# A change to a kernel

A Trainium2 kernel in Tile. Each change is traced through the code before it is run; then its result is given, and at the end why.

## The inputs

From the reference program:

~~~python
D_MODEL = 1024
BATCH = 1
SEQ = 1024
DEPTH = 2
N_MIXERS = 2
CHUNK = 64
NORM_EPS = 1e-6
L2_EPS = 1e-6
GLA_HEADS = 4
GLA_KEY = D_MODEL // 2
GLA_VAL = D_MODEL
GLA_DK = GLA_KEY // GLA_HEADS
GLA_DV = GLA_VAL // GLA_HEADS
GLA_RANK = 16
GLA_TAU = 16.0
GLA_IN = 2 * GLA_KEY + 2 * GLA_VAL + GLA_RANK
GDN_HEAD_DIM = 128
GDN_QK_HEADS = D_MODEL // GDN_HEAD_DIM
GDN_V_HEADS = 2 * GDN_QK_HEADS
GDN_KEY = GDN_QK_HEADS * GDN_HEAD_DIM
GDN_VAL = GDN_V_HEADS * GDN_HEAD_DIM
GDN_CONV = 4
GDN_CONV_CH = 2 * GDN_KEY + GDN_VAL
GDN_IN = GDN_CONV_CH + GDN_VAL + 2 * GDN_V_HEADS
D_FF = -(-8 * D_MODEL // (3 * 256)) * 256
kernel_name = 'gla_gated_deltanet_interleaved_hybrid'
_drawn_inputs = setup_inputs
def setup_inputs(seed: int = 0) -> dict:
    key = jax.random.key(seed)
    ks = jax.random.split(key, 20)
    f32 = jnp.float32
    n_gla = (DEPTH + 1) // 2
    n_gdn = DEPTH // 2
    def dense(k, shape, fan_in):
        return jax.random.normal(k, shape, f32) * fan_in ** -0.5
    def gain(k, shape):
        return 1.0 + 0.01 * jax.random.normal(k, shape, f32)
    x = jax.random.normal(ks[0], (BATCH, SEQ, D_MODEL), f32)
    gla_w_in = dense(ks[1], (n_gla, D_MODEL, GLA_IN), D_MODEL)
    gla_w_gate_up = dense(ks[2], (n_gla, GLA_RANK, GLA_KEY), GLA_RANK)
    gla_b_gate = 0.1 * jax.random.normal(ks[3], (n_gla, GLA_KEY), f32)
    gla_norm_w = gain(ks[4], (n_gla, GLA_DV))
    gla_w_out = dense(ks[5], (n_gla, GLA_VAL, D_MODEL), GLA_VAL)
    gdn_w_in = dense(ks[6], (n_gdn, D_MODEL, GDN_IN), D_MODEL)
    gdn_conv_w = dense(ks[7], (n_gdn, GDN_CONV, GDN_CONV_CH), GDN_CONV)
    gdn_a_log = jnp.log(jax.random.uniform(ks[8], (n_gdn, GDN_V_HEADS), f32, 1.0, 16.0))
    dt = jnp.exp(jax.random.uniform(ks[9], (n_gdn, GDN_V_HEADS), f32,
                                    math.log(1e-3), math.log(1e-1)))
    gdn_dt_bias = dt + jnp.log(-jnp.expm1(-dt))
    gdn_norm_w = gain(ks[10], (n_gdn, GDN_HEAD_DIM))
    gdn_w_out = dense(ks[11], (n_gdn, GDN_VAL, D_MODEL), GDN_VAL)
    mix_norm_w = gain(ks[12], (DEPTH, D_MODEL))
    ffn_norm_w = gain(ks[13], (DEPTH, D_MODEL))
    ffn_w_gate_up = dense(ks[14], (DEPTH, D_MODEL, 2 * D_FF), D_MODEL)
    ffn_w_down = dense(ks[15], (DEPTH, D_FF, D_MODEL), D_FF)
    final_norm_w = gain(ks[16], (D_MODEL,))
    return {
        'x': x,
        'gla_w_in': gla_w_in, 'gla_w_gate_up': gla_w_gate_up, 'gla_b_gate': gla_b_gate,
        'gla_norm_w': gla_norm_w, 'gla_w_out': gla_w_out,
        'gdn_w_in': gdn_w_in, 'gdn_conv_w': gdn_conv_w, 'gdn_a_log': gdn_a_log,
        'gdn_dt_bias': gdn_dt_bias, 'gdn_norm_w': gdn_norm_w, 'gdn_w_out': gdn_w_out,
        'mix_norm_w': mix_norm_w, 'ffn_norm_w': ffn_norm_w,
        'ffn_w_gate_up': ffn_w_gate_up, 'ffn_w_down': ffn_w_down,
        'final_norm_w': final_norm_w,
    }
def setup_inputs(seed=0):
    import zlib
    import numpy as np
    out = dict(_drawn_inputs(seed))
    spreads = {}
    factors = {'gla_norm_w': 26.989,
     'gdn_norm_w': 63.866,
     'mix_norm_w': 3.57,
     'ffn_norm_w': 19.03,
     'final_norm_w': 32.664}
    for name, (base, spread) in spreads.items():
        noise = np.random.default_rng([zlib.crc32(name.encode()), seed]).standard_normal(out[name].shape)
        drawn = base * np.exp(spread * noise) if base else spread * noise
        out[name] = __import__('jax').numpy.asarray(drawn.astype(out[name].dtype))
    for name, factor in factors.items():
        out[name] = (out[name] * factor).astype(out[name].dtype)
    return out
~~~

## The kernel

This version passes the check below. Parts that the changes do not touch are left out, as marked.

~~~python
from contextlib import ExitStack
import numpy as np
import concourse.bass as bass
import concourse.tile as tile
from concourse import bass_utils, mybir
F32 = mybir.dt.float32
F32R = mybir.dt.float32r
I32 = mybir.dt.int32
AF = mybir.ActivationFunctionType
ALU = mybir.AluOpType
PSUM = bass.MemoryType.PSUM
AX = mybir.AxisListType
P = 128
D = 1024
T = 1024
HT = 512
KT = 8
DFF = 2816
EPS = 1e-6
C = 4
# ... lines 21 to 26 stand in the diff
    for h in LEVELS[1:]:
        same = (i[:, None] // (2 * h)) == (i[None, :] // (2 * h))
        parts.append(same & (i[:, None] % (2 * h) < h) & (i[None, :] % (2 * h) >= h))
    reset = np.ones((P, HT))
    reset[:, ::P] = 0
    parts.append(reset)
# ... lines 33 to 41 stand in the diff
        self.dr = ctx.enter_context(tc.tile_pool(name="spill", bufs=1, space=bass.MemoryType.DRAM))
        self.pd = ctx.enter_context(tc.tile_pool(name="pd", bufs=3, space=PSUM))
        self.pp = ctx.enter_context(tc.tile_pool(name="pp", bufs=2, space=PSUM))
        self.pq = ctx.enter_context(tc.tile_pool(name="pq", bufs=3, space=PSUM))
        self.openh(a["x"][0])
        cst = self.cp.tile([P, 2 * P], F32, name="cst")
        nc.sync.dma_start(cst, a["const"][:, 0:2 * P])
        self.ident, self.upper = cst[:, 0:P], cst[:, P:2 * P]
        self.ones = self.cp.tile([P, P], F32, name="ones")
        nc.vector.memset(self.ones, 1.0)
        mix = self.columns("mix", [(a["mix_norm_w"].rearrange("l (k c) -> (l k) c", c=P), 16)])
        self.mixw = [mix[:, 8 * l:8 * l + 8] for l in range(2)]
    def openh(self, src):
        self.hs = self.tc.tile_pool(name="res", bufs=1, side="right", reuse_waits="tile")
# ... lines 56 to 61 left out
    def weightpools(self, es):
        self.wr, self.ws, self.tp = (self.pool(es, *x) for x in (("wraw", 2), ("wsplit", 2), ("units", 2)))
    def mixer(self, stage, l, src, w_out):
        with ExitStack() as es:
            self.xp = self.pool(es, "xmix", 1)
# ... lines 67 to 77 stand in the diff
        nc = self.nc
        n = sum(r for _, r in srcs)
        col = self.cp.tile([P, n], F32, name=f"col_{name}")
        rows = self.cp.tile([P, P], F32, name="rows", tag="rows")
        at = 0
        for src, r in srcs:
            nc.sync.dma_start(rows[at:at + r, :], src)
            at += r
        ps = self.prepps()
# ... lines 87 to 89 left out
    def loadrest(self):
        nc, a = self.nc, self.a
        flat = lambda t: t.rearrange("l (k c) -> (l k) c", c=P)
        col = self.columns("rest", [(flat(a["gla_b_gate"]), 4), (flat(a["gla_norm_w"]), 2), (a["gdn_norm_w"], 1),
                                    (flat(a["ffn_norm_w"]), 16)])
        self.bgate, self.glaw, self.gdnw = col[:, 0:4], col[:, 4:6], col[:, 6:7]
        self.ffnw = [col[:, 7 + 8 * l:15 + 8 * l] for l in range(2)]
        self.conv = self.columns("conv", [(a["gdn_conv_w"][0].rearrange("s (k c) -> (s k) c", c=P), P)])
        g = self.cp.tile([P, P], F32, name="gtrows", tag="rows")
# ... lines 99 to 104 stand in the diff
        hi = self.ws.tile(shape, F32R, name="whi", tag="whi")
        lo = self.ws.tile(shape, F32R, name="wlo", tag="wlo")
        for sl, src in srcs:
            nc.sync.dma_start(raw[:, :, sl], src)
        nc.scalar.copy(hi, raw)
        nc.gpsimd.tensor_tensor(out=lo, in0=raw, in1=hi.bitcast(F32), op=ALU.subtract)
        return hi, lo
    def loadcols(self, w, cols):
        v = w.rearrange("(k p) c -> p k c", p=P)
        at, srcs = 0, []
        for s, n in cols:
            srcs.append((slice(at, at + n), v[:, :, s:s + n]))
            at += n
        return self.loadw(srcs, [P, KT, at])
    def lowproj(self, w, c0, n, xs):
        nc = self.nc
        raw = self.wr.tile([P, KT, n], F32, name="raw", tag="raw")
        w2 = self.ws.tile([P, KT, 2 * n], F32R, name="w2", tag="whi")
        nc.sync.dma_start(raw, w.rearrange("(k p) c -> p k c", p=P)[:, :, c0:c0 + n])
        hi = w2[:, :, 0:n]
        nc.scalar.copy(hi, raw)
        nc.gpsimd.tensor_tensor(out=w2[:, :, n:2 * n], in0=raw, in1=hi.bitcast(F32), op=ALU.subtract)
        pss = []
        for x in xs:
            ps = self.dps()
            for k in range(KT):
                for i in ((1, 0) if k else (0, 1)):
                    nc.tensor.matmul(ps[0:n if i else 2 * n, :], hi[:, k, :] if i else w2[:, k, :], x[i][:, k, :],
# ... lines 133 to 140 stand in the diff
    def chan(self, ps, w, c0, x, ks=range(KT)):
        for k in ks:
            self.mm3(ps, [t[:, k, c0:c0 + P] for t in w], [t[:, k, :] for t in x], k == 0, k == ks[-1],
# ... lines 144 to 148 left out
    def rsqrt(self, s, n):
        nc = self.nc
        i = self.sm.tile([P, n], F32, name="rs_i", tag=f"rs_i{n}")
        y = self.sm.tile([P, n], F32, name="rs_y", tag=f"rs_y{n}")
        t = self.sm.tile([P, n], F32, name="rs_t", tag=f"rs_t{n}")
        nc.vector.tensor_scalar(out=i.bitcast(I32), in0=s.bitcast(I32), scalar1=1, scalar2=None,
# ... lines 155 to 164 stand in the diff
        self.nc.vector.tensor_scalar(out=s, in0=ss, scalar1=1.0 / dim, scalar2=EPS, op0=ALU.mult, op1=ALU.add)
        return self.rsqrt(s, n)
    def split(self, hi, lo, ps, w):
        nc = self.nc
        nc.scalar.activation(hi, ps, AF.Copy, scale=w)
        nc.vector.scalar_tensor_tensor(out=lo, in0=ps, scalar=w, in1=hi.bitcast(F32), op0=ALU.mult,
                                       op1=ALU.subtract)
    def normx(self, half, w, pool, scratch, tag="jk"):
# ... lines 173 to 175 left out
        r = self.normr(half, lambda i: scratch.tile([P, HT], F32, name="jk", tag=tag, bufs=2))
        for k in range(KT):
            xn = scratch.tile([P, C, P], F32, name="xn", tag=tag, bufs=2)
            src = self.hh[half][:, :, k * P:(k + 1) * P]
# ... lines 180 to 186 left out
    def normr(self, half, junktile):
        nc = self.nc
        ss = self.sm.tile([P, 2, C], F32, name="nss", tag="nss")
        for t in range(C):
            for i in range(2):
                junk = junktile(i)
                src = self.hh[half][:, t, i * HT:(i + 1) * HT]
# ... lines 194 to 201 left out
    def project(self, w, c0, xs):
        w = self.loadcols(w, [(c0, P)])
        for half, x in enumerate(xs):
            ps = self.dps()
# ... lines 206 to 212 stand in the diff
        return [self.dr.tile([P, T], F32, name=f"act{f}", tag=f"act{f}", bufs=2) for f in range(n)]
    def dps(self):
        return self.pd.tile([P, 512], F32, name="pd", tag="pd")
    def prepps(self):
        return self.pp.tile([P, 512], F32, name="pp", tag="pp")
    def seqps(self):
        return self.pq.tile([P, 512], F32, name="pq", tag="pq")
    def gla(self, es):
        nc, a = self.nc, self.a
        w_in = a["gla_w_in"][0]
        V, S, G, TE = nc.vector, nc.scalar, nc.gpsimd, nc.tensor
        act = self.acts(8)
        if True:
            with ExitStack() as en:
                sc = self.pool(en, "normx", 1)
# ... lines 228 to 265 left out
            def late(hd, U):
                for half in range(2):
                    U[half]["r"] = self.tp.tile([P, 2, HT], F32, name="r", tag="sz", bufs=3)
                for i in range(2):
                    for half, ps in self.project(w_in, 2048 + hd * 256 + i * P, xs):
                        S.activation(U[half]["r"][:, i, :], ps, AF.Silu)
# ... lines 272 to 295 left out
                eg = mx.tile([P, HT], F32, name="eg", tag="eg", bufs=2)
# ... lines 297 to 303 left out
                kt = mx.tile([P, HT], F32, name="kt", tag="kt", bufs=2)
                S.copy(kt, ps)
                st = mx.tile([P, C, P], F32, name="st", tag="st", bufs=2)
# ... lines 307 to 358 left out
                    sq = mx.tile([P, 256], F32, name="sq", tag="sq")
# ... lines 360 to 369 left out
            U = [[{}, {}] for _ in range(4)]
# ... lines 371 to 391 left out
    def gdn(self, es):
        nc, a = self.nc, self.a
        w_in = a["gdn_w_in"][0]
        V, S, G, TE = nc.vector, nc.scalar, nc.gpsimd, nc.tensor
        NQ, B = 8, 32
        act = self.acts(16)
        if True:
            with ExitStack() as en:
# ... lines 400 to 407 stand in the diff
            nbx = cp.tile([P, B, B], F32, name="nbx")
            xix = cp.tile([P, 2, 8, B], F32, name="xix")
            tmpx = cp.tile([P, 80], F32, name="tmpx")
            two = cp.tile([2 * B, B], F32, name="two")
# ... lines 412 to 414 left out
            dtb = cp.tile([P, 16], F32, name="dtb")
            G.dma_start(ea, a["gdn_a_log"].to_broadcast([P, 16]))
            G.dma_start(dtb, a["gdn_dt_bias"].to_broadcast([P, 16]))
            S.activation(ea, ea, AF.Exp)
# ... lines 419 to 431 stand in the diff
                beta = tl("beta")
                S.activation(beta, ba[:, :, 0:16], AF.Exp, scale=-1.0)
                V.tensor_scalar(out=beta, in0=beta, scalar1=1.0, scalar2=None, op0=ALU.add)
                V.reciprocal(beta, beta)
# ... lines 436 to 448 left out
                V.scalar_tensor_tensor(out=p, in0=xa, scalar=0.0, in1=p, op0=ALU.max, op1=ALU.add)
                V.tensor_tensor(out=g, in0=p, in1=bc(ea), op=ALU.mult)
                V.tensor_scalar(out=g, in0=g, scalar1=-1.0, scalar2=None, op0=ALU.mult)
                ghi, glo = tl("ghi", F32R), tl("glo", F32R)
# ... lines 453 to 461 stand in the diff
                S.activation(flat(eg), ps[:, 0:P], AF.Exp)
# ... lines 463 to 560 stand in the diff
                xi = xix[:, half].rearrange("p m i -> p (m i)")
# ... lines 562 to 592 stand in the diff
                    nc.sync.dma_start(d2[:, :, :, b, :].rearrange("b p m i -> (b p) m i"), xi[b * B:(b + 1) * B])
# ... lines 594 to 632 stand in the diff
                    first = half == 0 and c == 0
                    hd = 2 * hq
                    if first:
# ... lines 636 to 643 stand in the diff
                            V.scalar_tensor_tensor(out=t, in0=pk[:, h2 * P:(h2 + 1) * P],
                                                   scalar=gt["neg"][:, half * C + c, hd + h2:hd + h2 + 1],
                                                   in1=r["vt"][:, h2, c, :], op0=ALU.mult, op1=ALU.add)
                            rt.append(t)
                        for h2 in range(2):
                            t = mx.tile([P, P], F32, name="ts", tag=f"ts{h2}")
# ... lines 650 to 666 stand in the diff
                            for h2 in range(2):
                                ssl = slice(h2 * P, (h2 + 1) * P)
                                V.scalar_tensor_tensor(out=st[:, ssl], in0=st[:, ssl],
# ... lines 670 to 682 stand in the diff
                            V.scalar_tensor_tensor(out=o[:, c, h2, :], in0=pso, scalar=rqc, in1=ts[h2],
# ... lines 684 to 736 stand in the diff
        self.act = self.acts(NT)
        x = self.normx(0, self.ffnw[l], self.xp, self.tp, "vch")
        w = self.a["ffn_w_gate_up"][l]
        self.part = {}
        for f in range(HEAD):
            pss = []
            for b in range(2):
                ws = self.loadcols(w, [(b * DFF + f * P, P)])
# ... lines 745 to 757 left out
    def prod(self, ps, a, b, first=True):
        n = a[0].shape[1]
        for k in range(n):
            self.mm3(ps, [t[:, k, :] for t in a], [t[:, k, :] for t in b], first and k == 0, k == n - 1,
                     skip_group_check=not first)
# ... lines 763 to 772 left out
    def pool(self, es, name, bufs, **kw):
        return es.enter_context(self.tc.tile_pool(name=name, bufs=bufs, reuse_waits="tile", **kw))
    def operand(self, pool, src, eng, tag="o"):
        hi, lo = (pool.tile(src.shape, F32R, name=tag + n, tag=tag + n) for n in ("hi", "lo"))
        self.nc.scalar.copy(hi, src)
        eng.tensor_tensor(out=lo, in0=src, in1=hi.bitcast(F32), op=ALU.subtract)
        return hi, lo
    def guweights(self, pool, l, f):
        w = self.a["ffn_w_gate_up"][l].rearrange("(k p) c -> p k c", p=P)
        raws = []
        for kh in range(2):
            raw = pool.tile([P, 4, 2, P], F32, name="raw", tag=f"raw{kh}")
# ... lines 785 to 789 left out
    def inputsums(self, l, B):
        nc = self.nc
        V, S, G = nc.vector, nc.scalar, nc.gpsimd
# ... lines 793 to 802 left out
            r = self.normr(1, lambda i: tm.tile([P, HT], F32, name="jk", tag="xn"))
# ... lines 804 to 848 left out
    def gateups(self, l, B):
        nc = self.nc
        V, S, G = nc.vector, nc.scalar, nc.gpsimd
# ... lines 852 to 889 left out
                nc.sync.dma_start(self.act[f][:, 0:HT], p1)
    def outs(self, w, act):
# ... lines 892 to 905 stand in the diff
                    nc.sync.dma_start(x[:, i, :], act[i][:, th * HT:(th + 1) * HT])
                x = self.operand(oo, x, G, "ox")
                for ch in range(2):
# ... lines 909 to 913 left out
    def downs(self, w, act, most=3):
        nc = self.nc
        V, S, G = nc.vector, nc.scalar, nc.gpsimd
# ... lines 917 to 938 left out
                def operand(eng, tag, src):
                    hi, lo = (whole(oo, F32R, tag + x, tag + x) for x in ("hi", "lo"))
                    S.copy(hi, src)
                    eng.tensor_tensor(out=lo, in0=src, in1=hi.bitcast(F32), op=ALU.subtract)
                    return hi, lo
# ... lines 944 to 973 left out
    def final(self, out):
        nc = self.nc
        with self.tc.tile_pool(name="fin", bufs=3) as p, self.tc.tile_pool(name="finc", bufs=1) as c:
# ... lines 977 to 1041 left out
~~~

## The check

Each version is built for the chip and then run in the instruction-level simulator with its race detector on. The run must end, and the outputs must be finite and agree with the reference within bounds. A version can fail by a data race, a semaphore race, a deadlock, NaN or inf, wrong values, a read of memory that it has not written, or a refusal by the build. The simulator fills memory that was never written with NaN and refuses most reads of bytes that still belong to an earlier tile. Tile gives a tile its slot at its first write; tiles of one tag take their slots in the order in which the code first writes them, while other ready work may be reordered; a deadlock over slots is found when the kernel is built.

## Change 1, to the kernel above

~~~diff
--- before.py
+++ after.py
@@ -21,6 +21,7 @@
 LEVELS = (64, 32, 16, 8, 4, 2, 1)
 NT = DFF // P
 HEAD = 3
+MASKED = -65536.0
 def shape_constants():
     i = np.arange(P)
     parts = [np.eye(P), i[:, None] <= i[None, :], i[:, None] > i[None, :]]
@@ -33,9 +34,38 @@
     return np.ascontiguousarray(np.concatenate([p.astype(np.float32) for p in parts], axis=1))
 NMASK = len(LEVELS) - 1
 NCONST = (3 + NMASK) * P + HT
+class Event:
+    at = None
+class Order:
+    def __init__(self):
+        self.clock = 0.0
+    def set(self, e, after=0.0):
+        e.at = self.clock + after
+    def run(self, strands, dense):
+        live = [[g, 0.0] for g in strands]
+        fill = [dense, 0.0]
+        def go(x):
+            r = x[1].at if isinstance(x[1], Event) else x[1]
+            if r is None or r > self.clock:
+                return False
+            v = next(x[0], "end")
+            if v == "end":
+                x[0] = None
+            else:
+                x[1] = v if isinstance(v, Event) else self.clock + (v or 0.0)
+            return True
+        while live or fill[0]:
+            if any(go(x) for x in live):
+                live = [x for x in live if x[0]]
+            elif not (fill[0] and go(fill)):
+                at = [x[1].at if isinstance(x[1], Event) else x[1] for x in live + [fill] if x[0]]
+                at = [t for t in at if t is not None]
+                assert at, "strands wait for one another"
+                self.clock = max(self.clock, min(at)) + 0.01
 class Trunk:
     def __init__(self, ctx, tc, a):
         self.ctx, self.tc, self.nc, self.a = ctx, tc, tc.nc, a
+        self.order = Order()
         nc = tc.nc
         self.cp = ctx.enter_context(tc.tile_pool(name="const", bufs=1))
         self.sm = ctx.enter_context(tc.tile_pool(name="small", bufs=2))
@@ -67,11 +97,11 @@
             self.weightpools(es)
             act = stage(es)
         self.openh(src)
+        self.outs(w_out, act[:4])
         self.xs = self.tc.tile_pool(name="xhalf", bufs=1, reuse_waits="tile")
         self.xp = self.xs.__enter__()
         with ExitStack() as es:
             self.weightpools(es)
-            self.outs(w_out, act[:4])
             self.downs(w_out[4 * P:], act[4:], 2)
             self.ffnhead(l)
     def columns(self, name, srcs):
@@ -99,6 +129,8 @@
         nc.sync.dma_start(g, a["const"][:, 2 * P:3 * P])
         self.gt = self.cp.tile([P, P], F32R, name="gt")
         nc.vector.tensor_copy(self.gt, g)
+        self.cut = self.cp.tile([P, P], F32R, name="cut")
+        nc.vector.tensor_scalar(out=self.cut, in0=self.ident, scalar1=MASKED, scalar2=None, op0=ALU.mult)
     def loadw(self, srcs, shape):
         nc = self.nc
         raw = self.wr.tile(shape, F32, name="raw", tag="raw")
@@ -133,8 +165,16 @@
                                      start=k == 0 and i == 0, stop=k == KT - 1 and i == 0)
             pss.append(ps)
         return pss
+    def mm(self, out, lhsT, rhs, start=True, stop=True, **kw):
+        n = int(np.prod(out.shape[1:]))
+        self.order.clock += n * 0.00044 + 0.003 if lhsT.dtype == F32R else max(n * 0.00169, 0.05) + 0.008
+        self.nc.tensor.matmul(out, lhsT, rhs, start=start, stop=stop, **kw)
+    def turn(self, ps, src):
+        for c in range(C):
+            self.order.clock += 0.11
+            self.nc.tensor.transpose(ps[:, c * P:(c + 1) * P], src(c), self.ident)
     def mm3(self, ps, lhs, rhs, first, last, **kw):
-        mm = self.nc.tensor.matmul
+        mm = self.mm
         mm(ps, lhs[0], rhs[0], start=first, stop=False, **kw)
         mm(ps, lhs[0], rhs[1], start=False, stop=False, **kw)
         mm(ps, lhs[1], rhs[0], start=False, stop=last, **kw)
@@ -155,10 +195,15 @@
                                 op0=ALU.logical_shift_right)
         nc.vector.tensor_scalar(out=y.bitcast(I32), in0=i.bitcast(I32), scalar1=-1, scalar2=0x5f3759df,
                                 op0=ALU.mult, op1=ALU.add)
-        for _ in range(3):
-            nc.vector.tensor_tensor(out=t, in0=y, in1=y, op=ALU.mult)
-            nc.vector.scalar_tensor_tensor(out=t, in0=t, scalar=-0.5, in1=s, op0=ALU.mult, op1=ALU.mult)
-            nc.vector.scalar_tensor_tensor(out=y, in0=t, scalar=1.5, in1=y, op0=ALU.add, op1=ALU.mult)
+        V = nc.vector
+        r = 0.375 ** 0.5
+        V.tensor_tensor(out=t, in0=y, in1=y, op=ALU.mult)
+        V.scalar_tensor_tensor(out=t, in0=t, scalar=r, in1=s, op0=ALU.mult, op1=ALU.mult)
+        V.scalar_tensor_tensor(out=t, in0=t, scalar=-1.25 / r, in1=t, op0=ALU.add, op1=ALU.mult)
+        V.scalar_tensor_tensor(out=y, in0=t, scalar=1.875, in1=y, op0=ALU.add, op1=ALU.mult)
+        V.tensor_tensor(out=t, in0=y, in1=y, op=ALU.mult)
+        V.scalar_tensor_tensor(out=t, in0=t, scalar=-0.5, in1=s, op0=ALU.mult, op1=ALU.mult)
+        V.scalar_tensor_tensor(out=y, in0=t, scalar=1.5, in1=y, op0=ALU.add, op1=ALU.mult)
         return y
     def rstd(self, ss, n, dim):
         s = self.sm.tile([P, n], F32, name="rs_s", tag=f"rs_s{n}")
@@ -206,7 +251,7 @@
             self.chan(ps, w, 0, x)
             yield half, ps
     def gateout(self, pool, ps, w, sz, dst):
-        y = pool.tile([P, HT], F32, name="y", tag="y", bufs=2)
+        y = pool.tile([P, HT], F32, name="y", tag="y")
         self.nc.vector.scalar_tensor_tensor(out=y, in0=ps, scalar=w, in1=sz, op0=ALU.mult, op1=ALU.mult)
         self.nc.sync.dma_start(dst, y)
     def acts(self, n):
@@ -400,8 +445,8 @@
                 sc = self.pool(en, "normx", 1)
                 xs = [self.normx(half, self.mixw[1], self.xp, sc) for half in range(2)]
             self.closeh()
+            cp = self.pool(es, "gdnc", 1, side="right")
             mx = self.pool(es, "gdnm", 1, side="right")
-            cp = self.pool(es, "gdnc", 1, side="right")
             dr = es.enter_context(self.tc.tile_pool(name="gdnd", bufs=2, space=bass.MemoryType.DRAM))
             xt = cp.tile([P, 8, P], F32, name="xt")
             G.memset(xt, 0.0)
@@ -419,13 +464,15 @@
             def bc(t):
                 return t.unsqueeze(1).to_broadcast([P, KT, 16])
             def gates():
+                pls = self.lowproj(w_in, 6 * D, B, xs)
+                yield 2.0
                 ps = self.prepps()
-                for half, pl in enumerate(self.lowproj(w_in, 6 * D, B, xs)):
+                for half, pl in enumerate(pls):
                     low = mx.tile([2 * B, HT], F32, name="low", tag="raw", bufs=2)
                     S.copy(low, pl[0:2 * B, :])
                     for t in range(C):
                         n = half * C + t
-                        TE.matmul(ps[:, n * B:(n + 1) * B], low[:, t * P:(t + 1) * P], two, start=True, stop=True)
+                        self.mm(ps[:, n * B:(n + 1) * B], low[:, t * P:(t + 1) * P], two)
                 ba = ps[:, 0:KT * B].rearrange("p (c n) -> p c n", n=B)
                 tl = lambda nm, dt=F32: cp.tile([P, KT, 16], dt, name=nm, tag=nm)
                 tmp6 = mx.tile([P, 6, KT, 16], F32, name="tmp6", tag="t4")
@@ -453,9 +500,10 @@
                 V.tensor_copy(ghi, g)
                 V.tensor_tensor(out=glo, in0=g, in1=ghi.bitcast(F32), op=ALU.subtract)
                 flat = lambda t: t.rearrange("p c h -> p (c h)")
+                yield 10.0
                 ps = self.prepps()
-                TE.matmul(ps[:, 0:P], self.upper, flat(g), start=True, stop=True)
-                TE.matmul(ps[:, P:2 * P], self.ones, flat(g), start=True, stop=True)
+                self.mm(ps[:, 0:P], self.upper, flat(g))
+                self.mm(ps[:, P:2 * P], self.ones, flat(g))
                 eg, neg, egl, egd = tl("egk"), tl("neg"), tl("egl"), tl("egd")
                 S.copy(flat(egd), ps[:, 0:P])
                 V.tensor_tensor(out=flat(egd), in0=ps[:, P:2 * P], in1=flat(egd), op=ALU.subtract)
@@ -463,98 +511,175 @@
                 S.activation(flat(egl), ps[:, P:2 * P], AF.Exp)
                 S.activation(egd, egd, AF.Exp)
                 V.tensor_scalar(out=neg, in0=eg, scalar1=-1.0, scalar2=None, op0=ALU.mult)
-                return dict(beta=beta, ghi=ghi, glo=glo, eg=eg, neg=neg, egl=egl, egd=egd)
-            def conv(ct, nm, U):
+                gt.update(beta=beta, ghi=ghi, glo=glo, eg=eg, neg=neg, egl=egl, egd=egd)
+                O.set(gated, 4.0)
+            O = self.order
+            events = lambda: [Event() for _ in range(2 * NQ)]
+            gated, keyed, valued, scored, solved, joined, turned, passed, posted = Event(), *(events() for _ in range(8))
+            gt = {}
+            U = [{} for _ in range(2 * NQ)]
+            def project(c0, free):
+                w = self.loadcols(w_in, [(c0, P)])
+                for half, x in enumerate(xs):
+                    if free[half]:
+                        yield free[half]
+                    ps = self.dps()
+                    for k in range(KT):
+                        self.mm3(ps, [t[:, k, :] for t in w], [t[:, k, :] for t in x], k == 0, k == KT - 1)
+                        yield
+                    yield half, ps
+            def feed(work, done):
+                for v in work:
+                    if isinstance(v, tuple):
+                        done(*v)
+                    else:
+                        yield v
+            def before(hq, ev, n):
+                return [ev[2 * (hq - n) + half] if hq >= n else None for half in range(2)]
+            def conv(ct, nm, hq, free, ev):
                 tap = lambda s: self.conv[:, s * 32 + ct:s * 32 + ct + 1]
-                last = None
-                for half, ps in self.project(w_in, ct * P, xs):
-                    U[half][nm] = out = self.tp.tile([P, HT], F32, name=nm, tag=nm[0], bufs=4)
+                raws = []
+                def done(half, ps):
+                    U[2 * hq + half][nm] = out = self.tp.tile([P, HT], F32, name=nm, tag=nm[0], bufs=4)
                     raw = mx.tile([P, HT + 3], F32, name="raw", tag="raw", bufs=2)
+                    raws.append(raw)
                     S.copy(raw[:, 3:], ps)
                     if half == 0:
                         G.memset(raw[:, 0:3], 0.0)
-                        last = raw
                     else:
-                        G.tensor_copy(raw[:, 0:3], last[:, HT:HT + 3])
+                        G.tensor_copy(raw[:, 0:3], raws[0][:, HT:HT + 3])
                     S.activation(out, ps, AF.Copy, scale=tap(3))
                     for s in range(3):
                         V.scalar_tensor_tensor(out=out, in0=raw[:, s:s + HT], scalar=tap(s), in1=out,
                                                op0=ALU.mult, op1=ALU.add)
                     S.activation(out, out, AF.Silu)
-            def late(hq, U):
-                for half in range(2):
-                    U[half]["z"] = self.tp.tile([P, 2, HT], F32, name="sz", tag="sz", bufs=3)
+                    if ev:
+                        O.set(ev[2 * hq + half], 9.0)
+                yield from feed(project(ct * P, free), done)
+            def late(hq):
+                def done(half, ps):
+                    u = U[2 * hq + half]
+                    if i == 0:
+                        u["z"] = self.tp.tile([P, 2, HT], F32, name="sz", tag="sz", bufs=2)
+                    S.activation(u["z"][:, i, :], ps, AF.Silu)
                 for i in range(2):
-                    for half, ps in self.project(w_in, 4 * D + hq * 256 + i * P, xs):
-                        S.activation(U[half]["z"][:, i, :], ps, AF.Silu)
+                    yield from feed(project(4 * D + hq * 256 + i * P, before(hq, posted, 1)), done)
+            def dense():
+                for hq in range(NQ):
+                    yield from conv(8 + hq, "k", hq, before(hq, passed, 2), None)
+                    if hq == 0:
+                        yield from gates()
+                    yield from conv(hq, "q", hq, before(hq, passed, 2), keyed)
+                    if hq:
+                        yield from late(hq - 1)
+                    yield from conv(16 + 2 * hq, "v0", hq, before(hq, turned, 1), None)
+                    yield from conv(17 + 2 * hq, "v1", hq, before(hq, turned, 1), valued)
+                yield from late(NQ - 1)
             def cview(t):
                 return t.rearrange("p (c i) -> p c i", c=C)
-            def prep(hq, half, u):
-                q, k = u["q"], u["k"]
-                r = u
-                hc = slice(half * C, (half + 1) * C)
-                sc = lambda nm, n: mx.tile([P, n, C], F32, name=nm, tag=nm, bufs=3)
-                pk, pq = self.prepps(), self.prepps()
-                for c in range(C):
-                    sl = slice(c * P, (c + 1) * P)
-                    TE.matmul(pk[:, sl], k[:, sl], k[:, sl], start=True, stop=True)
-                for c in range(C):
-                    sl = slice(c * P, (c + 1) * P)
-                    TE.transpose(pq[:, sl], q[:, sl], self.ident)
-                s8 = sc("s8", 2)
-                jk = mx.tile([P, 2, C, P // 2], F32, name="jk", tag="raw", bufs=2)
-                for c in range(C):
-                    sl = slice(c * P, (c + 1) * P)
-                    j0, j1 = (jk[:, i].rearrange("p c w -> p (c w)")[:, 0:P] for i in range(2))
-                    S.activation(j0, pq[:, sl], AF.Square, accum_out=s8[:, 0, c:c + 1])
-                    V.scalar_tensor_tensor(out=j1, in0=pk[:, sl], scalar=1.0, in1=self.ident, op0=ALU.mult,
-                                           op1=ALU.mult, accum_out=s8[:, 1, c:c + 1])
-                s8f = s8.rearrange("p a c -> p (a c)")
-                V.tensor_scalar(out=s8f, in0=s8f, scalar1=EPS, scalar2=None, op0=ALU.add)
-                rs = self.rsqrt(s8.rearrange("p a c -> p (a c)"), 2 * C)
-                rsq, rsk = rs[:, 0:C], rs[:, C:2 * C]
-                rq, sk = sc("rq", 1), sc("sk", 1)
-                V.tensor_scalar(out=rq[:, 0, :], in0=rsq, scalar1=P ** -0.5, scalar2=None, op0=ALU.mult)
-                V.tensor_tensor(out=sk[:, 0, :], in0=s8[:, 1, :], in1=rsk, op=ALU.mult)
-                hv = lambda t: t[:, hc, 2 * hq:2 * hq + 2].rearrange("p c h -> p h c")
-                b2, nb2, b2d, egq = sc("b2", 2), sc("nb2", 2), sc("b2d", 2), sc("egq", 2)
-                rb = lambda t: t.unsqueeze(1).to_broadcast([P, 2, C])
+            def norms(hq):
+                ps = self.prepps()
+                us = U[2 * hq:2 * hq + 2]
+                for half in range(2):
+                    for i, nm in enumerate("qk"):
+                        sq = mx.tile([P, C, P], F32, name="sq", tag="t2", bufs=2)
+                        S.activation(sq.rearrange("p c i -> p (c i)"), us[half][nm], AF.Square)
+                        yield 1.5
+                        for c in range(C):
+                            n = half * 8 + i * C + c
+                            self.mm(ps[:, n:n + 1], sq[:, c, :], self.ones[:, 0:1])
+                sc = lambda nm, *n: mx.tile([P, *n], F32, name=nm, tag=nm, bufs=2)
+                s8 = sc("s8", 2, 2, C)
+                flat = s8.rearrange("p a b c -> p (a b c)")
+                V.tensor_scalar(out=flat, in0=ps[:, 0:16], scalar1=EPS, scalar2=None, op0=ALU.add)
+                rs = self.rsqrt(flat, 16).rearrange("p (a b c) -> p a b c", a=2, b=2)
+                rsq, rsk = rs[:, :, 0, :], rs[:, :, 1, :]
+                rq, sk = sc("rq", 2, C), sc("sk", 2, C)
+                V.tensor_scalar(out=rq, in0=rsq, scalar1=P ** -0.5, scalar2=None, op0=ALU.mult)
+                V.tensor_tensor(out=sk, in0=s8[:, :, 1, :], in1=rsk, op=ALU.mult)
+                hv = lambda t: t[:, :, 2 * hq:2 * hq + 2].rearrange("p (a c) h -> p a h c", a=2)
+                rb = lambda t: t.unsqueeze(2).to_broadcast([P, 2, 2, C])
+                b2, nb2, b2d, egq = (sc(nm, 2, 2, C) for nm in ("b2", "nb2", "b2d", "egq"))
                 V.tensor_tensor(out=b2, in0=hv(gt["beta"]), in1=rb(rsk), op=ALU.mult)
                 V.tensor_tensor(out=b2, in0=b2, in1=rb(rsk), op=ALU.mult)
                 V.tensor_scalar(out=nb2, in0=b2, scalar1=-1.0, scalar2=None, op0=ALU.mult)
                 V.tensor_tensor(out=b2d, in0=b2, in1=hv(gt["egd"]), op=ALU.mult)
-                V.tensor_tensor(out=egq, in0=hv(gt["eg"]), in1=rb(rq[:, 0, :]), op=ALU.mult)
-                r.update(rq=rq, b2=b2, b2d=b2d, egq=egq)
+                V.tensor_tensor(out=egq, in0=hv(gt["eg"]), in1=rb(rq), op=ALU.mult)
+                for half, u in enumerate(us):
+                    u.update(rq=rq[:, half], sk=sk[:, half], b2=b2[:, half], nb2=nb2[:, half], b2d=b2d[:, half],
+                             egq=egq[:, half])
+            def prep(n):
+                hq, half = divmod(n, 2)
+                u = U[n]
+                hc = slice(half * C, (half + 1) * C)
+                if n == 0:
+                    yield gated
+                if half == 0:
+                    yield keyed[n]
+                    yield keyed[n + 1]
+                    yield from norms(hq)
+                    yield 4.0
+                if n >= 2:
+                    yield joined[n - 2]
+                q, k = u["q"], u["k"]
                 dec = mx.tile([P, 2, C, P], F32, name="dec", tag="t1")
                 up = self.upper.unsqueeze(1).to_broadcast([P, C, P])
                 for h2 in range(2):
-                    ps = self.prepps()
-                    for i, nm in enumerate(("ghi", "glo")):
+                    rhs = []
+                    for nm in ("ghi", "glo"):
                         gs = gt[nm].bitcast(F32)[:, hc, 2 * hq + h2:2 * hq + h2 + 1].to_broadcast([P, C, P])
                         rh = mx.tile([P, C, P], F32R, name="rh", tag="t2", bufs=2)
                         G.tensor_tensor(out=rh, in0=up, in1=gs, op=ALU.mult)
-                        TE.matmul(ps, self.gt, rh.rearrange("p c i -> p (c i)"), start=i == 0, stop=i == 1)
+                        rhs.append(rh)
+                    yield 3.0
+                    ps = self.prepps()
+                    psv = cview(ps)
+                    self.mm(psv, self.cut, self.gt.unsqueeze(1).to_broadcast([P, C, P]), True, False)
+                    self.mm(psv, self.gt, rhs[0], False, False)
+                    self.mm(psv, self.gt, rhs[1], False, True)
                     S.activation(dec[:, h2].rearrange("p c i -> p (c i)"), ps, AF.Exp)
-                    G.tensor_tensor(out=dec[:, h2], in0=dec[:, h2], in1=up, op=ALU.mult)
-                nt = mx.tile([P, 8, P], F32, name="nt", tag="nt")
-                at = mx.tile([P, 8, P], F32, name="at", tag="at", bufs=2)
+                yield 1.5
+                nt = mx.tile([P, 8, P], F32, name="nt", tag="nt", bufs=2)
+                pk = self.prepps()
+                for c in range(C):
+                    sl = slice(c * P, (c + 1) * P)
+                    self.mm(pk[:, sl], k[:, sl], k[:, sl])
                 for h2 in range(2):
                     for c in range(C):
                         V.scalar_tensor_tensor(out=nt[:, h2 * C + c, :], in0=pk[:, c * P:(c + 1) * P],
-                                               scalar=nb2[:, h2, c:c + 1], in1=dec[:, h2, c, :],
+                                               scalar=u["nb2"][:, h2, c:c + 1], in1=dec[:, h2, c, :],
                                                op0=ALU.mult, op1=ALU.mult)
+                O.set(scored[n], 4.0)
+                u["nt"] = nt
+                yield 2.0
+                if n >= 2:
+                    yield passed[n - 2]
+                u["at"] = at = mx.tile([P, 8, P], F32, name="at", tag="at", bufs=2)
+                ps = self.prepps()
+                for c in range(C):
+                    sl = slice(c * P, (c + 1) * P)
+                    self.mm(ps[:, sl], k[:, sl], q[:, sl])
+                for h2 in range(2):
+                    V.tensor_tensor(out=at[:, h2 * C:(h2 + 1) * C, :], in0=cview(ps), in1=dec[:, h2], op=ALU.mult)
+                yield 2.5
+                yield valued[n]
+                u["vt"] = vt = mx.tile([P, 2, C, P], F32, name="vt", tag="vt", bufs=2)
+                for h2 in range(2):
+                    ps = self.prepps()
+                    self.turn(ps, lambda c: u[f"v{h2}"][:, c * P:(c + 1) * P])
+                    V.tensor_tensor(out=vt[:, h2], in0=cview(ps), in1=u["sk"].unsqueeze(2).to_broadcast([P, C, P]),
+                                    op=ALU.mult)
+                O.set(turned[n], 2.0)
+            def solve(n):
+                half = n % 2
+                yield scored[n]
+                nt = U[n]["nt"]
                 d1 = dr.tile([4, 8, B, B], F32, name="d1", tag="d1")
                 for b in range(4):
                     sb = slice(b * B, (b + 1) * B)
                     nc.sync.dma_start(d1[b].rearrange("p j i -> j p i"), nt[sb, :, sb])
                 for b in range(4):
                     nc.sync.dma_start(nbx[b * B:(b + 1) * B], d1.rearrange("b p j i -> (b p) j i"))
-                ps = self.prepps()
-                for c in range(C):
-                    sl = slice(c * P, (c + 1) * P)
-                    TE.matmul(ps[:, sl], k[:, sl], q[:, sl], start=True, stop=True)
-                for h2 in range(2):
-                    V.tensor_tensor(out=at[:, h2 * C:(h2 + 1) * C, :], in0=cview(ps), in1=dec[:, h2], op=ALU.mult)
                 for b in range(4):
                     sb = slice(b * B, (b + 1) * B)
                     G.memset(nt[sb, :, sb], 0.0)
@@ -562,31 +687,17 @@
                 G.memset(xi, 0.0)
                 for b in range(4):
                     G.memset(xi[b * B:(b + 1) * B, b::B + 4], 1.0)
-                r.update(sk=sk, at=at, nt=nt)
-            def solve(hq, half, u):
-                r = u
-                k, sk = u["k"], r["sk"]
-                ps = self.prepps()
-                for c in range(C):
-                    sl = slice(c * P, (c + 1) * P)
-                    TE.transpose(ps[:, sl], k[:, sl], self.ident)
-                kt = mx.tile([P, HT], F32, name="kt", tag="kt")
-                S.copy(kt, ps)
-                vt = mx.tile([P, 2, C, P], F32, name="vt", tag="vt")
-                for h2 in range(2):
-                    ps = self.prepps()
-                    for c in range(C):
-                        sl = slice(c * P, (c + 1) * P)
-                        TE.transpose(ps[:, sl], u[f"v{h2}"][:, sl], self.ident)
-                    V.tensor_tensor(out=vt[:, h2], in0=cview(ps), in1=sk[:, 0, :].unsqueeze(2).to_broadcast([P, C, P]),
-                                    op=ALU.mult)
+                yield 6.0
                 xv = xix[:, half].rearrange("p m i -> p i m")
                 for s in range(B - 1):
-                    n, w = B - 1 - s, s // 4 + 1
-                    tv = tmpx[:, 0:n * w].rearrange("p (i m) -> p i m", m=w)
-                    V.tensor_tensor(out=tv, in0=nbx[:, s, s + 1:].unsqueeze(2).to_broadcast([P, n, w]),
-                                    in1=xv[:, s:s + 1, 0:w].to_broadcast([P, n, w]), op=ALU.mult)
+                    m, w = B - 1 - s, s // 4 + 1
+                    tv = tmpx[:, 0:m * w].rearrange("p (i m) -> p i m", m=w)
+                    V.tensor_tensor(out=tv, in0=nbx[:, s, s + 1:].unsqueeze(2).to_broadcast([P, m, w]),
+                                    in1=xv[:, s:s + 1, 0:w].to_broadcast([P, m, w]), op=ALU.mult)
                     V.tensor_tensor(out=xv[:, s + 1:, 0:w], in0=xv[:, s + 1:, 0:w], in1=tv, op=ALU.add)
+                    yield 0.75
+                if n:
+                    yield joined[n - 1]
                 d2 = dr.tile([4, 8, 8, 4, B], F32, name="d2", tag="d2")
                 xi = xix[:, half]
                 for b in range(4):
@@ -594,39 +705,52 @@
                 for b in range(4):
                     sb = slice(b * B, (b + 1) * B)
                     nc.sync.dma_start(xt[sb, :, sb], d2[b].rearrange("p m g i -> (m g) p i"))
-                r.update(kt=kt, vt=vt)
-            def join(r):
-                nt = r["nt"]
-                tt = mx.tile([P, 8, P], F32, name="tt", tag="tt")
+                O.set(solved[n], 8.0)
+            def join(n):
+                yield solved[n]
+                if n >= 2:
+                    yield passed[n - 2]
+                nt = U[n]["nt"]
+                tt = mx.tile([P, 8, P], F32, name="tt", tag="tt", bufs=2)
                 xd = mx.tile([P, 8, P], F32, name="xd", tag="t3")
                 V.transpose(xd.rearrange("p a b -> p (a b)"), xt.rearrange("p a b -> p (a b)"))
                 S.copy(tt, xt)
+                yield 2.5
                 rr = mx.tile([P, 8, P], F32, name="rr", tag="t4")
                 def quad(lhs, rhs, h2, kn=P, n=P):
                     ps = self.seqps()
                     for c in range(C):
-                        TE.matmul(ps[0:n, c * P + P - n:(c + 1) * P], lhs[0:kn, h2 * C + c, 0:n],
-                                  rhs[0:kn, h2 * C + c, P - n:P], start=True, stop=True)
+                        self.mm(ps[0:n, c * P + P - n:(c + 1) * P], lhs[0:kn, h2 * C + c, 0:n],
+                                rhs[0:kn, h2 * C + c, P - n:P])
                     return cview(ps)[0:n, :, P - n:P]
                 hs = [slice(h2 * C, (h2 + 1) * C) for h2 in range(2)]
                 up = lambda t, h2, n: t[0:n, hs[h2], P - n:P]
                 for h2 in range(2):
                     S.copy(rr[:, hs[h2], :], quad(nt, xd, h2))
+                    yield 0.5
+                yield 1.5
                 for h2 in range(2):
                     V.tensor_tensor(out=up(tt, h2, 96), in0=up(tt, h2, 96), in1=quad(rr, xt, h2, n=96), op=ALU.add)
+                    yield 0.5
+                yield 1.5
                 ya = mx.tile([96, 8, P], F32, name="ya", tag="t3")
                 for h2 in range(2):
                     S.copy(up(ya, h2, 96), quad(rr, tt, h2, n=96))
+                    yield 0.5
+                yield 1.2
                 for h2 in range(2):
                     V.tensor_tensor(out=up(tt, h2, 64), in0=up(tt, h2, 64), in1=quad(rr, ya, h2, kn=96, n=64), op=ALU.add)
-                r["tt"] = tt
-            def seq(hq, half, u):
-                r = u
+                U[n]["tt"] = tt
+                O.set(joined[n], 1.5)
+            def seq(n):
+                hq, half = divmod(n, 2)
+                r = u = U[n]
+                yield joined[n]
+                yield turned[n]
                 if half == 0:
                     self.state = mx.tile([P, 256], F32, name="gstate", tag="gstate", bufs=2)
                 st = self.state
                 q, k = u["q"], u["k"]
-                o = mx.tile([P, C, 2, P], F32, name="o", tag="o")
                 ss = mx.tile([P, C, 2], F32, name="oss", tag="oss", bufs=2)
                 for c in range(C):
                     sl = slice(c * P, (c + 1) * P)
@@ -636,8 +760,14 @@
                         rt = [r["vt"][:, h2, c, :] for h2 in range(2)]
                     else:
                         pk = self.seqps()
-                        TE.matmul(pk[:, 0:256], k[:, sl], st, start=True, stop=True)
-                        TE.matmul(pk[:, 256:512], q[:, sl], st, start=True, stop=True)
+                        self.mm(pk[:, 0:256], k[:, sl], st)
+                        self.mm(pk[:, 256:512], q[:, sl], st)
+                    if c == 0:
+                        ps = self.seqps()
+                        self.turn(ps, lambda c: k[:, c * P:(c + 1) * P])
+                        kt = mx.tile([P, HT], F32, name="kt", tag="kt")
+                        S.copy(kt, ps)
+                    if not first:
                         rt, ts = [], []
                         for h2 in range(2):
                             t = mx.tile([P, P], F32, name="rt", tag=f"rt{h2}")
@@ -650,17 +780,19 @@
                             S.activation(t, pk[:, 256 + h2 * P:256 + (h2 + 1) * P], AF.Copy,
                                          scale=r["egq"][:, h2, c:c + 1])
                             ts.append(t)
+                        yield 1.8
                     pw = self.seqps()
                     for h2 in range(2):
-                        TE.matmul(pw[:, h2 * P:(h2 + 1) * P], r["tt"][:, h2 * C + c, :], rt[h2], start=True, stop=True)
+                        self.mm(pw[:, h2 * P:(h2 + 1) * P], r["tt"][:, h2 * C + c, :], rt[h2])
                     un = mx.tile([P, 2, P], F32, name="un", tag="un")
                     ud = mx.tile([P, 2, P], F32, name="ud", tag="ud")
                     for h2 in range(2):
                         S.activation(ud[:, h2, :], pw[:, h2 * P:(h2 + 1) * P], AF.Copy, scale=r["b2d"][:, h2, c:c + 1])
                     for h2 in range(2):
                         S.activation(un[:, h2, :], pw[:, h2 * P:(h2 + 1) * P], AF.Copy, scale=r["b2"][:, h2, c:c + 1])
+                    yield 2.0
                     if not (half == 1 and c == C - 1):
-                        TE.matmul(pw[:, 256:512], r["kt"][:, sl], ud.rearrange("p a b -> p (a b)"), start=True, stop=True)
+                        self.mm(pw[:, 256:512], kt[:, sl], ud.rearrange("p a b -> p (a b)"))
                         if first:
                             V.tensor_copy(st, pw[:, 256:512])
                         else:
@@ -670,13 +802,16 @@
                                                        scalar=gt["egl"][:, half * C + c, hd + h2:hd + h2 + 1],
                                                        in1=pw[:, 256 + h2 * P:256 + (h2 + 1) * P],
                                                        op0=ALU.mult, op1=ALU.add)
+                    if c == 0:
+                        if n:
+                            yield posted[n - 1]
+                        o = mx.tile([P, C, 2, P], F32, name="o", tag="o")
                     po = self.seqps()
                     for h2 in range(2):
-                        TE.matmul(po[:, h2 * P:(h2 + 1) * P], r["at"][:, h2 * C + c, :], un[:, h2, :],
-                                  start=True, stop=True)
+                        self.mm(po[:, h2 * P:(h2 + 1) * P], r["at"][:, h2 * C + c, :], un[:, h2, :])
                     for h2 in range(2):
                         pso = po[:, h2 * P:(h2 + 1) * P]
-                        rqc = r["rq"][:, 0, c:c + 1]
+                        rqc = r["rq"][:, c:c + 1]
                         if first:
                             V.tensor_scalar(out=o[:, c, h2, :], in0=pso, scalar1=rqc, scalar2=None, op0=ALU.mult)
                         else:
@@ -684,53 +819,31 @@
                                                    op0=ALU.mult, op1=ALU.add)
                         sq = mx.tile([P, P], F32, name="osq", tag=f"ts{h2}")
                         S.activation(sq, o[:, c, h2, :], AF.Square, accum_out=ss[:, c, h2:h2 + 1])
+                    if c < C - 1:
+                        yield 1.8
                 u["o"] = o, ss
-            def post(hq, half, u):
+                O.set(passed[n], 1.0)
+            def post(n):
+                hq, half = divmod(n, 2)
+                u = U[n]
+                yield passed[n]
                 o, ss = u["o"]
                 rs = self.rstd(ss.rearrange("p c h -> p (c h)"), 2 * C, P)
                 for h2 in range(2):
-                    ps = self.seqps()
                     V.tensor_tensor(out=o[:, :, h2, :], in0=o[:, :, h2, :], op=ALU.mult,
                                     in1=rs[:, h2:2 * C:2].unsqueeze(2).to_broadcast([P, C, P]))
-                    for c in range(C):
-                        TE.transpose(ps[:, c * P:(c + 1) * P], o[:, c, h2, :], self.ident)
+                yield 5.0
+                for h2 in range(2):
+                    ps = self.seqps()
+                    self.turn(ps, lambda c: o[:, c, h2, :])
                     self.gateout(mx, ps, self.gdnw, u["z"][:, h2, :],
                                  act[2 * hq + h2][:, half * HT:(half + 1) * HT])
-            U = [[{}, {}] for _ in range(NQ)]
-            k_ = lambda hq: hq < NQ and conv(8 + hq, "k", U[hq])
-            q_ = lambda hq: hq < NQ and conv(hq, "q", U[hq])
-            def v_(hq):
-                if hq < NQ:
-                    conv(16 + 2 * hq, "v0", U[hq])
-                    conv(17 + 2 * hq, "v1", U[hq])
-            run = lambda f, hq, half: hq < NQ and f(hq, half, U[hq][half])
-            k_(0)
-            gt = gates()
-            q_(0)
-            prep(0, 0, U[0][0])
-            v_(0)
-            solve(0, 0, U[0][0])
-            join(U[0][0])
-            prep(0, 1, U[0][1])
-            k_(1)
-            late(0, U[0])
-            for hq in range(NQ):
-                solve(hq, 1, U[hq][1])
-                seq(hq, 0, U[hq][0])
-                q_(hq + 1)
-                run(prep, hq + 1, 0)
-                v_(hq + 1)
-                post(hq, 0, U[hq][0])
-                join(U[hq][1])
-                run(solve, hq + 1, 0)
-                seq(hq, 1, U[hq][1])
-                if hq + 1 < NQ:
-                    late(hq + 1, U[hq + 1])
-                k_(hq + 2)
-                run(prep, hq + 1, 1)
-                post(hq, 1, U[hq][1])
-                if hq + 1 < NQ:
-                    join(U[hq + 1][0])
+                O.set(posted[n])
+            def each(f):
+                for n in range(2 * NQ):
+                    yield from f(n)
+            with self.tc.manual_schedule(engines={mybir.EngineType.PE}):
+                O.run([each(seq), each(post), each(join), each(prep), each(solve)], dense())
         return act
     def ffnhead(self, l):
         nc = self.nc
@@ -892,14 +1005,14 @@
         nc = self.nc
         V, S, G = nc.vector, nc.scalar, nc.gpsimd
         with ExitStack() as es:
-            ar, oo = self.pool(es, "oraw", 1), self.pool(es, "oops", 2)
+            ar, oo = self.pool(es, "oraw", 1), self.pool(es, "oops", 1)
             wv = w.rearrange("(k p) c -> p k c", p=P)
             raws = []
             for ch in range(2):
                 r = ar.tile([P, 4, HT], F32, name="rw", tag=f"rw{ch}")
                 nc.sync.dma_start(r, wv[:, 0:4, ch * HT:(ch + 1) * HT])
                 raws.append(r)
-            ws = [self.operand(oo, r, G, "ow") for r in raws]
+            ws = [self.operand(oo, r, G, f"ow{ch}") for ch, r in enumerate(raws)]
             for th in range(2):
                 x = ar.tile([P, 4, HT], F32, name="rx", tag="rx")
                 for i in range(4):
~~~

### Trace

1. Hunks in order.
 - `MASKED`; `Event` and `Order`, a trace-time list scheduler; `self.order`.
 - `mixer`: `outs` moves ahead of pool `xhalf` and of the weight pools.
 - `loadrest`: new constant `cut` [P,P] F32R.
 - `mm`, `turn`, `mm3`: PE calls through a clock.
 - `rsqrt`: new polynomial.
 - `gateout`: tag `y` loses `bufs=2`.
 - `gdn`: `cp` opens before `mx`; `gates` becomes a generator; `conv`, `late`, `prep`, `solve`, `join`, `seq` and `post` become strands; `norms` is new; `nt`, `tt`, `vt` get two slots, `sz` goes from 3 to 2; the PE runs under `manual_schedule`.
 - `outs`: `oops` has bufs 1, tags `ow0`, `ow1`.

2. `rsqrt`. With u = y²s, the lines give t = r·u, then (r·u − 1.25/r)·r·u = 0.375u² − 1.25u, since r² = 0.375. Then y ← y(1.875 − 1.25u + 0.375u²), the third-order step. A seed error near 3.4% falls to about 2.5·0.034³ = 1e-4, and the Newton step brings it near 1.5e-8. The values hold.

3. Mask. Does `cut` mask the right triangle? out[j,i] = Σ cut[k,j]·gt[k,i] = −65536·[j>i]. The kept set is j≤i, which is what `up` kept. On j>i the two `rh` products sum over k with k>j and k≤i, an empty set, so the exponent is −65536 and Exp gives 0. −65536 is a power of two and exact. `start` is True only on the first of three matmuls that follow each other without a yield, each covering all 512 columns of one bank, so the flags are those that the Trainium skill's PSUM page asks for. `cut` and `gt` are written by VectorE as F32R in `loadrest`, before any mixer-1 use. The removed GpSimd multiply by `up` is replaced.

4. `norms`. `sq[:, c, :]` as stationary against a ones column gives per-token sums at column half·8 + i·4 + c, for columns 0..15, all written before `ps[:, 0:16]` is read. The view `p (a b c)` has a = half, b = q/k, c, matching. Each N=1 matmul starts its own group, so clearing bits of the bank loses nothing. `b2[:, half]` is [P, h, C], which fits `u["nb2"][:, h2, c:c+1]`; `rq[:, half]` is [P,C], matching the changed `rqc`. `hv` splits 8 chunks as a=2, c=4, correctly.

5. Slots. PE order is code order here, so it is enough that every older holder has its last access earlier in code.
 - `nt`, 2 slots: prep n waits `joined[n - 2]`; join's first quads are the last readers.
 - `tt`: join n waits `passed[n - 2]`. `at` and `vt`: prep n waits the same.
 - `k`, `q`, 4 slots: tile 2hq+half replaces 2(hq−2)+half, guarded by `before(hq, passed, 2)`; hq=2, half 1 waits `passed[1]`; hq=7 half 0 waits `passed[10]`.
 - `v`, 4 slots: v0h0, v0h1, v1h0, v1h1; the next hq waits `turned` of the same half.
 - `sz`, 2 slots: `late(hq)` waits `posted` of hq−1.
 - `norms` small tiles, 2 slots: `norms(hq+1)` follows prep(2hq+1), which yielded `passed[2hq-1]`, so hq−1 is finished.
 - `o`, 1 slot: `posted[n - 1]` stands before its first write; `y` is sequential inside `post`.
 - `t2` belongs to prep alone; `t3`, `t4` to join once gates has ended; `ts0`/`ts1` are re-tagged only after the `ts[h2]` read.
 Each closes on a printed wait or on code order inside one strand.

6. PSUM slots. `pd` (3) is taken only by dense; `pp` (2) only by gates and then prep, separated by `gated`. `pq` (3) is shared by seq, join and post. Can `pw`, held across `yield 2.0` and written again at `pw[:, 256:512]`, block join's quads on the PE? While it is held, each quad or post tile is read by a copy, an add or `gateout`'s multiply emitted in the same strand before its next yield, and `pk` is consumed before `pw`. One long holder leaves two slots that free themselves, given that slots come from a free pool. The deadlock does not follow.

7. Shared single buffers. `xt` is rewritten in solve n only after `yield joined[n - 1]`, when join n−1's last `quad(rr, xt, ...)` is already emitted. `nbx` and `tmpx` belong to the solve strand; Tile orders the DMA against VectorE. `xix` alternates by `half`. In solve, the memset of the `nt` diagonal follows the DMA reads of it in code, and join's quads come later, so they see zeros.

8. `z`. `post` waits only `passed[n]`, then reads `u["z"]`; nothing waits for `late`. Can post(n) be emitted first? One dense projection costs 48·0.228 ≈ 11 µs.
 - First trip: after q(0) dense runs v0, v1, k1, q1, then late(0), ending near 66 µs plus strand PE time, about 85. seq(0) needs keyed (+9), norms and scores (about 30 in total), a solve of 6 + 31·0.75 + 8, a join near 10 and four chunks, so post reads past 100.
 - Middle: q(hq), late(hq−1), v, k, q, late(hq). z's half 0 lands about 120 after q(hq), counting strand PE time; the solve chain puts post near 150. If strands lag, dense is blocked on `passed[2hq-1]`, but seq(2hq) must still be joined and run its chunks plus 5.0.
 - Last: `late(7)` follows v1(7) directly, which is earlier.
 The margin is tens of µs by estimate; no event guards it.

9. Trace-time cycle. k(hq) needs passed[2hq−3]; that seq needs v(hq−2), z(hq−2) and joins, all issued by dense iteration hq−1. v(hq) needs turned[2hq−1], which needs passed[2hq−3]. No circle, so the `assert at` is not reached.

10. `outs` and space. `openh(src)` precedes `outs`; its own `oraw`/`oops` pools close inside, and no printed line uses `xp` or the weight pools. Slots: 4 `ow` tiles and 2 `ox` of 8 KiB give 48 KiB, below the former 64. gdn grows by 12 KiB for `nt`, `tt`, `vt`, loses 4 KiB (`sz`) and 2 KiB (`y`), and gains 512 B for `cut`. The total cannot be formed from the printed lines.

11. Operands. New GpSimd operations stay in SBUF; PSUM is read by ScalarE and VectorE, one PSUM input each. `gt["neg"]` and others are filled by `gt.update` before `gated`.

12. Weighing. No certain fault was found. The riskiest access is `u["z"][:, h2, :]` in `post`, closed only by the simulated clock; next come the space total and the `pq` slot pressure. The forecast is a pass.

Verdict before the run: it passes the check (chance of passing: 74 in 100).

### Result

The version read memory that it had not written, or went out of bounds.

~~~text
RuntimeError: Attempt to read data for sbuf tensor sz_14561 (id: 1957) accessed memory that's potentially conflicting with
  - sz_13171 (line 563, 
~~~

## Trying a fix

The message says that a read through `sz_14561` touched bytes that still belonged to `sz_13171`; line 563 goes with the latter, and the text is cut there. In `late`, a `z` tile is made at `i == 0`, and `[:, 1, :]` is written only after another projection of both halves. `post` waits for `passed[n]` alone. Emitted between the two writes, it finds `u["z"]`, so no key is missing, but its `h2 == 1` read precedes the only write of that half. With two slots, those bytes were the older tile's. Step 8 saw the missing event and trusted the simulated clock. The change's split into strands removed the old fixed order. The repair needs an event per tile, set at `i == 1` and awaited in `post`. More slots would leave the read unwritten. The other printed handoffs between strands have events.

~~~diff
--- before.py
+++ after.py
@@ -517,4 +517,5 @@
             events = lambda: [Event() for _ in range(2 * NQ)]
             gated, keyed, valued, scored, solved, joined, turned, passed, posted = Event(), *(events() for _ in range(8))
+            opened = events()
             gt = {}
             U = [{} for _ in range(2 * NQ)]
@@ -563,4 +564,6 @@
                         u["z"] = self.tp.tile([P, 2, HT], F32, name="sz", tag="sz", bufs=2)
                     S.activation(u["z"][:, i, :], ps, AF.Silu)
+                    if i == 1:
+                        O.set(opened[2 * hq + half], 1.0)
                 for i in range(2):
                     yield from feed(project(4 * D + hq * 256 + i * P, before(hq, posted, 1)), done)
@@ -828,4 +831,5 @@
                 u = U[n]
                 yield passed[n]
+                yield opened[n]
                 o, ss = u["o"]
                 rs = self.rstd(ss.rearrange("p c h -> p (c h)"), 2 * C, P)
~~~

Both halves of `z` are now written in code before `post` reads either. The new risk is a circle: `late(hq)` waits for `posted` of `hq - 1`, whose `z` came from `late(hq - 1)`, earlier in `dense`. The `k`, `q` and `v` waits reach back only to `passed[2 * hq - 3]`, so they also close. When `seq` waits for `posted[n - 1]`, its `pw` is already consumed. No tile is added. A hidden later fault or a bound on values remains possible. Chance of passing: 86 in 100.

The patched version passed the check.

The run confirms that the missing wait was the fault; the patched version was not run on a chip. The patch cures it. It orders slightly more than the fault needs: `yield opened[n]` also holds `rstd` and the scaling of `o`, which do not read `z`. "only after another projection of both halves" is too much for half 0: its second plane follows the first projection's half 1 and the second's half 0.

## Why change 1 failed

Tile can make a read wait only for writes traced before it, and `Order.run` decides the traced order. A value passed between strands therefore needs its last write traced before its first read.

Before the change the code fixed that order: `late(0, U[0])` stood ahead of the loop, and in the loop `late(hq + 1, U[hq + 1])` stood an iteration ahead of the `post` calls that read its tiles.

A chip would be harmed: by the traced order the read precedes its write, so the output would be multiplied by stale gate values (not run).

The trace in hindsight. Step 8 asked the right question, then closed it with "The margin is tens of µs by estimate". It also conceded "no event guards it".

The middle trip named the hold on dense but did not count what dense still owes after it. `k` of head hq+1 precedes `late(hq)`, and its half 1 waits `passed[2hq-1]`. From there to z's second plane of half 0, dense may still owe 8 + 16 + 8 + 8 + 8 = 48 `mm3`, about 33 µs at 0.685 each on the simulated clock, at lowest priority.

seq(2hq) can start as soon as seq(2hq-1) ends, 1.0 before that event. The step relied on its join still being due, yet `join` waits only `solved[n]` and `passed[n - 2]`, so it can already be done. From the end of seq(2hq-1) the printed delays then give roughly 1 + 5 + 0.9 to `posted[2hq-1]`, 16.8 to the end of seq, and 1 + 5 to the read: about 30 µs, with only the 0.9 of `post`'s transposes counted as PE time. The margin is gone.

Step 5 checked `sz` only for reuse of the slot, not for write before read. Step 9 listed z among seq's needs, though no line of the failing version waits for it. In the patched version `opened[n]` supplies that wait.

To carry over. When a fixed call order is replaced by strands driven by an estimated clock, check that every value passed between strands is ordered by an event, or by a chain of events and order within a strand, that leads from its last write to its first read. A time estimate is not an order.
